# A change to a kernel

A Trainium2 kernel in raw Bass. Each change is traced through the code before it is run; then its result is given, and at the end why.

## The inputs

From the reference program:

~~~python
D_MODEL = 1024
BATCH = 1
SEQ = 256
DEPTH = 2
HEAD_DIM = 64
D_MIX = D_MODEL
D_FF = 2752
EPS = 1e-6
NEG_INF = -1e30
BLOCK = 128
CONV_CH = D_MODEL // 2
CONV_WIDTH = 31
SWA_Q_HEADS = (D_MIX - CONV_CH) // HEAD_DIM
SWA_KV_HEADS = 2
SWA_GROUP = SWA_Q_HEADS // SWA_KV_HEADS
SWA_WINDOW = 128
EVEN_IN = 2 * CONV_CH + (SWA_Q_HEADS + 2 * SWA_KV_HEADS) * HEAD_DIM
DIL_HEADS = 8
DIL_PAIRS = ((128, 1), (512, 4), (2048, 16))
POOL_CH = D_MIX - DIL_HEADS * HEAD_DIM
POOL_SIZES = (2, 4, 8, 16)
POOL_GROUP = POOL_CH // len(POOL_SIZES)
ODD_IN = 3 * DIL_HEADS * HEAD_DIM + POOL_CH
N_EVEN = (DEPTH + 1) // 2
N_ODD = DEPTH // 2
MLA_HEADS = 4
MLA_Q_RANK = 256
MLA_KV_RANK = 128
MLA_NOPE = 64
MLA_ROPE = 32
MLA_V = 64
ROPE_THETA = 10000.0
CONV_WIDTH_2 = 256
CONV_K = 3
DSA_HEADS = 4
DSA_HEAD_DIM = 64
IDX_HEADS = 8
IDX_DIM = 32
DSA_TOPK_MAX = 256
GLA_HEADS = 4
GLA_DK = 32
GLA_DV = 64
GLA_GATE_RANK = 16
GLA_TAU = 16.0
GLA_CHUNK = 64
N_BRANCH = 4
BRANCH_WIDTH = 256
def setup_inputs(seed=0):
    out = dict(first_inputs(seed))
    for name, value in second_inputs(seed + 1).items():
        if name != "x":
            out[name + "_2"] = value
    return out
def setup_inputs(seed=0):
    import zlib
    import numpy as np
    out = dict(_drawn_inputs(seed))
    spreads = {}
    factors = {'ev_ln_b': 3.139,
     'ev_q_norm_g': 4.541,
     'ev_k_norm_g': 4.591,
     'ev_sinks': 5.369,
     'od_q_norm_g': 4.733,
     'od_k_norm_g': 5.153,
     'mla_q_norm_g_2': 8.0,
     'mla_kv_norm_g_2': 5.663,
     'gla_b_gate_2': 3.865,
     'gla_norm_g_2': 3.167}
    for name, (base, spread) in spreads.items():
        noise = np.random.default_rng([zlib.crc32(name.encode()), seed]).standard_normal(out[name].shape)
        drawn = base * np.exp(spread * noise) if base else spread * noise
        out[name] = __import__('jax').numpy.asarray(drawn.astype(out[name].dtype))
    for name, factor in factors.items():
        out[name] = (out[name] * factor).astype(out[name].dtype)
    return out
~~~

## The kernel

This version passes the check below. Parts that the changes do not touch are left out, as marked.

~~~python
from contextlib import ExitStack
import numpy as np
import concourse.bass as bass
from concourse import mybir
F32 = mybir.dt.float32
F32R = mybir.dt.float32r
I32 = mybir.dt.int32
ALU = mybir.AluOpType
ACT = mybir.ActivationFunctionType
AX = mybir.AxisListType.X
D = 1024
KD = 8
S = 256
F1 = 2752
F2 = 2816
EPS = 1e-6
NEG = -1e30
TAKEN = -3e38
CH = 2048
NS = 3
NH = 2
CONV_W = 31
PAD = 32
CONSTS = {}
def _consts():
    parts = []
    def put(name, a):
        a = np.ascontiguousarray(a, dtype=np.float32).reshape(128, -1)
        CONSTS[name] = (sum(p.shape[1] for p in parts), a.shape[1])
        parts.append(a)
# ... lines 31 to 37 left out
    def both(f):
        return np.concatenate([f(d) for d in dist], axis=1)
    def hide(ok):
        return np.where(ok, 0.0, NEG)
# ... lines 42 to 51 left out
    parts[0] = first[:, 0:keep]
# ... lines 53 to 64 left out
CONST_ARRAY, KEEP, FIRST, SECOND = _consts()
class Queues:
    def __init__(self, nc, ctx):
        self.nc, self.ctx = nc, ctx
        self.q = {e: [] for e in ("pe", "act", "dve", "pool", "sp")}
        self.sem = {e: ctx.enter_context(nc.semaphore("s_" + e)) for e in ("pe", "act", "dve", "pool")}
        self.n = dict.fromkeys(self.q, 0)
        self.seen = {e: {} for e in self.q}
        self.names = {}
        self.pend = {e: [] for e in self.q}
    def waits(self, e, after):
        for a in after:
            if a is None:
                continue
            if isinstance(a, list):
                self.waits(e, a)
                continue
            s, v = a
            if self.seen[e].get(id(s), 0) < v:
                self.seen[e][id(s)] = v
                self.q[e].append(("wait", s, v))
    def op(self, e, fn, *after, sig=True):
        if self.pend[e]:
            p, self.pend[e] = self.pend[e], []
            self.waits(e, p)
        self.waits(e, after)
        if not sig:
            self.q[e].append(("op", fn, None, 0))
            return None
        self.n[e] += 1
        self.q[e].append(("op", fn, self.sem[e], 1))
        return (self.sem[e], self.n[e])
    def dma(self, e, out, src, sem, value, *after, **k):
        self.waits(e, after)
        self.q[e].append(("op", lambda g, o=out, s=src, k=k: g.dma_start(o, s, **k), sem, 16))
        return (sem, value)
    def last(self, e):
        return (self.sem[e], self.n[e]) if self.n[e] else None
    def fence(self, *more):
        t = [self.last(e) for e in ("pe", "act", "dve", "pool")] + list(more)
        for e in ("pe", "act", "dve", "pool"):
            self.pend[e] = [x for x in t if x is not None]
    def emit(self, block):
        for e, deco in (("pe", block.tensor), ("act", block.scalar), ("dve", block.vector),
                        ("pool", block.gpsimd), ("sp", block.sync)):
            items = self.q[e]
            def run(eng, items=items):
                for it in items:
                    if it[0] == "wait":
                        eng.wait_ge(it[1], it[2])
                    else:
                        ins = it[1](eng)
                        if it[2] is not None:
                            ins.then_inc(it[2], it[3])
            deco(run)
def build(nc, A, out, upto=99, frm=0):
    ctx = ExitStack()
    with ctx:
        Q = Queues(nc, ctx)
        op = Q.op
        def sb(name, shape, dt=F32, c=ctx):
            return c.enter_context(nc.sbuf_tensor(name, shape, dt))
        class Region:
            def __init__(self, t, lo, hi):
                self.t, self.at, self.hi = t, lo, hi
            def __call__(self, name, shape, c=None):
                n = int(np.prod(shape[1:]))
                v = self.t[0:shape[0], self.at:self.at + n]
                self.at += n
                assert self.at <= self.hi, (name, self.at, self.hi)
                if len(shape) == 3:
                    v = v.rearrange("p (a b) -> p a b", a=shape[1])
                if len(shape) == 4:
                    v = v.rearrange("p (a b c) -> p a b c", a=shape[1], b=shape[2])
                return v
        def sem(name):
            return ctx.enter_context(nc.semaphore(name))
        banks = [ctx.enter_context(nc.psum_tensor(f"ps{i}", [128, 512], F32)) for i in range(8)]
        free = [(i, None) for i in range(8)]
        def bank():
            i, t = free.pop(0)
            return i, banks[i], t
        def release(i, *t):
            free.append((i, list(t)))
        def mm(o, l, r, start, stop, *after, sig=None):
            return op("pe", lambda e: e.matmul(o, l, r, start=start, stop=stop), *after,
                      sig=stop if sig is None else sig)
        def mm3(o, lh, ll, rh, rl, start, stop, *after, sig=False):
            mm(o, lh, rh, start, False, *after, sig=False)
            mm(o, lh, rl, False, False, sig=False)
            return mm(o, ll, rh, False, stop, sig=sig)
        def tp(o, i, idn, *after, sig=True):
            return op("pe", lambda e: e.transpose(o, i, idn), *after, sig=sig)
        def act(o, i, f, *after, **k):
            return op("act", lambda e: e.activation(o, i, f, **k), *after)
        def cp(o, i, *after, e="dve"):
            if e == "act":
                return act(o, i, ACT.Copy, *after)
            return op(e, lambda g: g.tensor_copy(o, i), *after)
        def tt(o, a, b, f, *after, e="dve"):
            return op(e, lambda g: g.tensor_tensor(o, a, b, f), *after)
        def ts(o, a, s1, s2, f1, f2, *after, e="dve"):
            if f2 is None:
                return op(e, lambda g: g.tensor_scalar(o, a, s1, None, f1), *after)
            return op(e, lambda g: g.tensor_scalar(o, a, s1, s2, f1, f2), *after)
        def stt(o, a, s, b, f1, f2, *after):
            return op("dve", lambda g: g.scalar_tensor_tensor(out=o, in0=a, scalar=s, in1=b, op0=f1, op1=f2), *after)
        def ttr(o, a, b, scale, init, f1, f2, acc, *after):
            return op("dve", lambda g: g.tensor_tensor_reduce(out=o, in0=a, in1=b, scale=scale, scalar=init,
                                                              op0=f1, op1=f2, accum_out=acc), *after)
        def red(o, a, f, *after):
            return op("dve", lambda g: g.tensor_reduce(o, a, AX, f), *after)
        def rcp(o, a, *after):
            return op("dve", lambda g: g.reciprocal(o, a), *after)
        def memset(o, v, *after, e="pool"):
            return op(e, lambda g: g.memset(o, v), *after)
        xs = sb("xs", [128, 2, D])
        hTh = sb("hTh", [128, KD, S], F32R)
        hTl = sb("hTl", [128, KD, S], F32R)
        stage = [sb(f"stage{i}", [128, CH]) for i in range(NS)]
        whi = [sb(f"whi{i}", [128, CH], F32R) for i in range(NH)]
        wlo = [sb(f"wlo{i}", [128, CH], F32R) for i in range(NH)]
        NCC = max(FIRST, KEEP + SECOND)
        cst = sb("cst", [128, NCC])
        st8 = sb("st8", [128, 16])
        phalf = sb("phalf", [128, 32])
        gcol = sb("gcol", [128, 8, 11])
        junk = sb("junk", [128, D], mybir.dt.bfloat16)
        R2 = sb("R2", [128, S])
        dg = sb("dg", [128, 2, 128])
        def C(name, lo=0, n=None):
            o, w = CONSTS[name]
            return cst[:, o + lo:o + (w if n is None else lo + n)]
        ident = C("ident")
        s_x, s_c, s_o = sem("s_x"), sem("s_c"), sem("s_o")
        s_st = [sem(f"s_st{i}") for i in range(NS)]
        s_g = sem("s_g")
        s_par = sem("s_par")
        s_k = sem("s_k")
        Q.dma("sp", xs[:, :, :], A["x"][0].rearrange("(t p) d -> p t d", p=128), s_x, 16)
        t_c = Q.dma("sp", cst[:, 0:KEEP], A["consts"][:, 0:KEEP], s_k, 16)
        t_x = {(t, n): (s_x, 16) for t in range(2) for n in range(2)}
        t_ph = memset(phalf[:, :], -0.5)
        npar = [0]
        def par(o, src, *after):
            npar[0] += 16
            return Q.dma("act", o, src, s_par, npar[0], *after, allow_slow_non_contiguous=True)
        plan = []
        def view(c, shape):
            n = int(np.prod(shape))
            v = c[:, 0:n]
            if len(shape) == 2:
                return v.rearrange("p (a b) -> p a b", a=shape[0])
            return v
        def plan_cols(w, k0, nk, c0, nc_):
            src = w[k0 * 128:(k0 + nk) * 128, c0:c0 + nc_].rearrange("(k p) n -> p k n", p=128)
            plan.append(([(0, src, (nk, nc_))], nk * nc_))
        def plan_rows(w, rows):
            plan.append(([(i * 1024, w[r:r + 128, :], (1, 1024)) for i, r in enumerate(rows)], 1024 * len(rows)))
        def plan_up(wg, wu, F):
            c = 0
            while c < F:
                n = min(256, F - c)
                plan_cols(wg, 0, 8, c, n)
                plan_cols(wu, 0, 8, c, n)
                c += n
        def row_starts(F):
            r = [i * 128 for i in range(F // 128)]
            if F % 128:
                r.append(F - 128)
            return r
        def plan_down(w, F):
            r = row_starts(F)
            for i in range(0, len(r), 2):
                plan_rows(w, r[i:i + 2])
        def plan_x(w, c0, n):
            if n <= 256:
                plan_cols(w, 0, 8, c0, n)
            else:
                plan_cols(w, 0, 4, c0, n)
                plan_cols(w, 4, 4, c0, n)
# ... lines 246 to 251 left out
        def plan_ffn(i):
            wg, wu, wd, F = ffns[i]
            plan_up(wg, wu, F)
            plan_down(wd, F)
        ev, od = A["ev_w_in"][0], A["od_w_in"][0]
        X2 = [(0, 416), (1184, 512), (1696, 512), (2208, 440)]
        FILL = [(1, False), (3, False), (1, True), (2, False), (0, False), (3, True), (2, True), (0, True)]
        def plan_even():
            for c in (0, 256):
                plan_cols(ev, 0, 8, c, 256)
                plan_cols(ev, 0, 8, 512 + c, 256)
            plan_x(ev, 1024, 512)
            plan_x(ev, 1536, 256)
            plan_down(A["ev_w_out"][0], 1024)
        def plan_odd():
            for c in (0, 512, 1024):
                plan_x(od, c, 512)
            for c in (1536, 1792):
                plan_cols(od, 0, 8, c, 256)
            plan_down(A["od_w_out"][0], 1024)
        def plan_mixer2(l):
# ... lines 273 to 277 left out
            for n, merge in FILL:
                if merge:
                    plan_rows(A["w_branch_2"][l, n], [0, 128])
                else:
                    for c in range(4):
                        plan_cols(w2, 0, 8, 2648 + 1024 * n + 256 * c, 256)
# ... lines 284 to 287 left out
        for p in plans[frm:upto]:
            p()
        stage_free = [None] * NS
        stage_ready = {}
        half_free = [None] * NH
        split_done = {}
        nxt = {"dma": 0, "split": 0, "use": 0}
        def issue_dma():
            i = nxt["dma"]
            if i >= len(plan):
                return
            nxt["dma"] += 1
            s = i % NS
            parts, n = plan[i]
            k = stage_count[s]
            for off, src, shape in parts:
                k += 1
                dst = stage[s][:, off:off + shape[0] * shape[1]]
                if len(src.shape) == 3:
                    dst = dst.rearrange("p (a b) -> p a b", a=shape[0])
                t = Q.dma("sp", dst, src, s_st[s], 16 * k, stage_free[s])
            stage_count[s] = k
            stage_ready[i] = t
        stage_count = [0] * NS
        def issue_split():
            i = nxt["split"]
            if i >= len(plan):
                return
            nxt["split"] += 1
            s, h = i % NS, i % NH
            n = plan[i][1]
            t1 = act(whi[h][:, 0:n], stage[s][:, 0:n], ACT.Copy, stage_ready[i], half_free[h])
            t2 = tt(wlo[h][:, 0:n], stage[s][:, 0:n], whi[h][:, 0:n].bitcast(F32), ALU.subtract, t1, half_free[h])
            stage_free[s] = t2
            split_done[i] = t2
            issue_dma()
        def take():
            i = nxt["use"]
            nxt["use"] += 1
            return i, whi[i % NH], wlo[i % NH], split_done[i]
        def used(i, t):
            half_free[i % NH] = t
            issue_split()
        issue_dma()
        gsrc = [A["norm_g"][l, j] for l in range(2) for j in range(3)]
        for l in range(2):
            gsrc += [A["attn_norm_g_2"][l], A["ffn_norm_g_2"][l]]
        gfin = sb("gfin", [128, D])
        grow = gfin[0:10, :]
        for i, g in enumerate(gsrc):
            Q.dma("act", grow[i:i + 1, :], g.rearrange("(a n) -> a n", a=1), s_g, 16 * (i + 1))
        t_g = (s_g, 160)
        issue_dma()
        t_c1 = Q.dma("sp", cst[:, KEEP:FIRST], A["consts"][:, KEEP:FIRST], s_c, 16)
        for _ in range(NS - 2):
            issue_dma()
        def split_T(ps, dh, dl, t, scale=1.0):
            a = act(dh, ps, ACT.Copy, t, scale=scale)
            if scale == 1.0:
                return tt(dl, ps, dh.bitcast(F32), ALU.subtract, a)
            return stt(dl, ps, scale, dh.bitcast(F32), ALU.mult, ALU.subtract, a)
        def transposed(src, nk, dh, dl, after):
            toks = []
            for k0 in range(0, nk, 2):
                b, ps, f = bank()
                m = min(2, nk - k0)
                for j in range(m):
                    for t in range(2):
                        c = (2 * j + t) * 128
                        w = tp(ps[:, c:c + 128], src(k0 + j, t), ident, f, after(k0 + j, t), t_c,
                               sig=(j == m - 1 and t == 1))
                o = slice(k0, k0 + m)
                z = split_T(ps[:, 0:m * 256], dh[:, o, :].rearrange("p k s -> p (k s)"),
                            dl[:, o, :].rearrange("p k s -> p (k s)"), w)
                release(b, z)
                toks.append(z)
            return toks
        def power(o, a, n, *after):
            return tt(o, a, phalf[:, 0:n], ALU.pow, *after, t_ph, e="pool")
        def rms_col(tin):
            a = Q.last("act")
            for t in range(2):
                a = act(junk[:, :], xs[:, t, :], ACT.Square, tin[t, 0], tin[t, 1], a, accum_out=st8[:, t:t + 1])
            b = ts(st8[:, 2:4], st8[:, 0:2], 1.0 / D, EPS, ALU.mult, ALU.add, a)
            return power(st8[:, 4:6], st8[:, 2:4], 2, b)
        def norm_T(i, tin):
            hr = []
            for k in range(KD):
                b, ps, f = bank()
                for t in range(2):
                    w = tp(ps[:, t * 128:t * 128 + 128], xs[:, t, k * 128:k * 128 + 128], ident, f,
                           tin[t, k // 4], t_c, sig=(t == 1))
                g = gcol[:, k, i:i + 1]
                a = act(hTh[:, k, :], ps[:, 0:256], ACT.Copy, w, t_gc, scale=g)
                z = stt(hTl[:, k, :], ps[:, 0:256], g, hTh[:, k, :].bitcast(F32), ALU.mult, ALU.subtract, a)
                release(b, z)
                hr.append(z)
            tcol = rms_col(tin)
            def row():
                for t in range(2):
                    z = ts(dg[:, t, :], ident, st8[:, 4 + t:5 + t], 512.0, ALU.mult, ALU.mult, tcol)
                b, ps, f = bank()
                for t in range(2):
                    w = mm(ps[:, t * 128:t * 128 + 128], C("ones"), dg[:, t, :], True, True, f, z)
                z = cp(R2[:, :], ps[:, 0:256], w)
                release(b, z)
                return z
            return hr, tcol, row
        R22 = R2[:, :].unsqueeze(1).broadcast_to([128, 2, S])
        def two(x):
            return x.rearrange("p (a s) -> p a s", a=2)
        def up_tile(ps, c0, wh, wl, w_cols, col, sd, hready, f):
            wvh, wvl = view(wh, (8, w_cols)), view(wl, (8, w_cols))
            for k in range(8):
                t = mm3(ps[:, c0:c0 + 256], wvh[:, k, col:col + 128], wvl[:, k, col:col + 128],
                        hTh[:, k, :], hTl[:, k, :], k == 0, k == 7, f, sd, hready[k], sig=(k == 7))
            return t
        def x_cols(n, hready):
            bb = [bank(), bank()]
            nk = 8 if n <= 256 else 4
            for c in range(8 // nk):
                i, wh, wl, sd = take()
                vh, vl = view(wh, (nk, n)), view(wl, (nk, n))
                toks = []
                for t in range(2):
                    sl = slice(t * 128, t * 128 + 128)
                    for kk in range(nk):
                        k = c * nk + kk
                        tk = mm3(bb[t][1][:, 0:n], hTh[:, k, sl], hTl[:, k, sl], vh[:, kk, :], vl[:, kk, :],
                                 k == 0, k == 7, bb[t][2], sd, hready[k], sig=(kk == nk - 1))
                    toks.append(tk)
                used(i, toks[-1])
            return [(bb[t][0], bb[t][1], toks[t]) for t in range(2)]
        def by_token(o, ps, t, *after, e="act"):
            if e == "act":
                return act(o, ps, ACT.Copy, *after, scale=st8[:, 4 + t:5 + t])
            return ts(o, ps, st8[:, 4 + t:5 + t], None, ALU.mult, None, *after)
        def down(parts, coef, xfree=None):
            bb = [[bank() for n in range(2)] for t in range(2)]
            nk = len(parts)
            for k0 in range(0, nk, 2):
                i, wh, wl, sd = take()
                for n in range(2):
                    for t in range(2):
                        for k in range(k0, min(nk, k0 + 2)):
                            h, lo, sl, tk = parts[k]
                            c = (k - k0) * 1024 + n * 512
                            w = mm3(bb[t][n][1][:, :], h[sl, t * 128:t * 128 + 128], lo[sl, t * 128:t * 128 + 128],
                                    wh[sl, c:c + 512], wl[sl, c:c + 512], k == 0, k == nk - 1,
                                    bb[t][n][2], sd, tk, sig=(k == nk - 1 or (t == 1 and n == 1 and k % 2 == 1)))
                        bb[t][n] = (bb[t][n][0], bb[t][n][1], bb[t][n][2], w)
                used(i, w)
            toks = {}
            for n in range(2):
                for t in range(2):
                    b, ps, _, w = bb[t][n]
                    o = xs[:, t, n * 512:(n + 1) * 512]
                    if coef == 1.0:
                        z = tt(o, ps[:, :], o, ALU.add, w)
                    else:
                        z = stt(o, ps[:, :], coef, o, ALU.mult, ALU.add, w)
                    release(b, z)
                    toks[t, n] = z
            return toks
        everyrow = slice(0, 128)
        def ffn(i, gl, tin, coef):
            F = ffns[i][3]
            nf = len(row_starts(F))
            with ExitStack() as c:
                fh = sb(f"fh{i}", [128, 22, S], F32R, c)
                fl = sb(f"fl{i}", [128, 22, S], F32R, c)
                sg = [sb(f"sg{i}_{j}", [128, 2 * S], c=c) for j in range(2)]
                hr, tcol, row = norm_T(gl, tin)
                tR = None
                parts = []
                sg_free = [None, None]
                f = 0
                col = 0
                while col < F:
                    n = min(256, F - col)
                    offs = [0, 128] if n == 256 else [0, n - 128]
                    bb = [bank(), bank()]
                    i0, wh, wl, sd = take()
                    for j in range(2):
                        tg = up_tile(bb[j][1], 0, wh, wl, n, offs[j], sd, hr, bb[j][2])
                    used(i0, tg)
                    if tR is None:
                        tR = row()
                    i0, wh, wl, sd = take()
                    tu = []
                    for j in range(2):
                        tu.append(up_tile(bb[j][1], 256, wh, wl, n, offs[j], sd, hr, None))
                    used(i0, tu[1])
                    for j in range(2):
                        b, ps, _ = bb[j]
                        s = sg[f % 2]
                        m = tt(two(s[:, :]), two(ps[:, :]), R22, ALU.mult, tu[j], sg_free[f % 2], tR)
                        release(b, m)
                        a = act(s[:, 0:256], s[:, 0:256], ACT.Silu, m)
                        m = tt(s[:, 0:256], s[:, 0:256], s[:, 256:512], ALU.mult, a)
                        h = act(fh[:, f, :], s[:, 0:256], ACT.Copy, m)
                        lo = tt(fl[:, f, :], s[:, 0:256], fh[:, f, :].bitcast(F32), ALU.subtract, h)
                        sg_free[f % 2] = lo
                        sl = slice(64, 128) if (n != 256 and j == 1) else everyrow
                        parts.append((fh[:, f, :], fl[:, f, :], sl, lo))
                        f += 1
                    col += n
                assert f == nf
                r = down(parts, coef)
            return r
        def run(*gens):
            gens = [g for g in gens]
            while gens:
                for g in list(gens):
                    try:
                        next(g)
                    except StopIteration:
                        gens.remove(g)
        def heads_T(dst, d, H, src, after, scale=None, e="act"):
            toks = []
            for h0 in range(0, H, 2):
                b, ps, f = bank()
                m = min(2, H - h0)
                for j in range(m):
                    for t in range(2):
                        c = (2 * j + t) * 128
                        w = tp(ps[0:d, c:c + 128], src(h0 + j, t), ident, f, after, t_c,
                               sig=(j == m - 1 and t == 1))
                o = dst[:, h0:h0 + m, :].rearrange("p h s -> p (h s)")
                if e == "act":
                    k = {} if scale is None else {"scale": scale}
                    z = act(o, ps[0:d, 0:m * 256], ACT.Copy, w, **k)
                elif scale is None:
                    z = cp(o, ps[0:d, 0:m * 256], w)
                else:
                    z = ts(o, ps[0:d, 0:m * 256], scale, None, ALU.mult, None, w)
                release(b, z)
                toks.append(z)
            return toks
        def attention(name, al, H, qT, kT, vN, mask, scale, ready, dst, sink=None, mult=None):
# ... lines 528 to 603 left out
            return done
        def head_norm(name, al, src, H, d, after, sq=None):
            if sq is None:
                sq = al(name + "_sq", [128, 2, H * d])
            r = al(name + "_r", [128, 2, H])
            a = act(sq[:, :, :], src, ACT.Square, after)
            z = red(r[:, :, :], sq[:, :, :].rearrange("p t (h d) -> p t h d", h=H), ALU.add, a)
            z = ts(r[:, :, :], r[:, :, :], 1.0 / d, EPS, ALU.mult, ALU.add, z)
            rf = r[:, :, :].rearrange("p t h -> p (t h)")
            return r, power(rf, rf, 2 * H, z)
        def even_mixer(gl, tin):
            with ExitStack() as c:
                hr, tcol, row = norm_T(gl, tin)
                Q.fence()
                def sbc(name, shape):
                    return sb(name, shape, c=c)
# ... lines 620 to 624 left out
                vr = sb("ev_vr", [128, 4], c=c)
                tR = None
                qkv = sb("ev_qkv", [128, 2, 768], c=c)
                qT = sb("ev_qT", [64, 8, S], c=c)
# ... lines 629 to 639 left out
                Q.waits("act", fenced)
                par(cwr[0:31, :], A["ev_conv_w"][0])
                par(cwr[31:32, :], A["ev_conv_b"])
                par(cwr[32:33, :], A["ev_ln_g"])
                par(cwr[33:34, :], A["ev_ln_b"])
                par(qg[:, 0:1], A["ev_q_norm_g"][0].rearrange("(p a) -> p a", a=1))
                par(qg[:, 1:2], A["ev_k_norm_g"][0].rearrange("(p a) -> p a", a=1))
                tpar = par(sk[:, :], A["ev_sinks"].broadcast_to([128, 8]))
                b, ps, f = bank()
                for j in range(4):
                    w = tp(ps[:, j * 34:(j + 1) * 34], cwr[:, j * 128:(j + 1) * 128], ident[0:34, 0:34], f, tpar, t_c)
                tcw = cp(cw[:, :, :].rearrange("p a b -> p (a b)"), ps[:, 0:136], w)
                release(b, tcw)
                tch = ts(cw[:, :, 0:31], cw[:, :, 0:31], 0.5, None, ALU.mult, None, tcw)
                du = [None] * 4
                for j0 in (0, 2):
                    bb = [bank(), bank()]
                    for c0 in (0, 256):
                        i0, wh, wl, sd = take()
                        tl = [up_tile(bb[j][1], c0, wh, wl, 256, j * 128, sd, hr, bb[j][2]) for j in range(2)]
                        used(i0, tl[1])
                        if tR is None:
                            tR = row()
                    for j in range(2):
                        z = tt(two(th[j][:, :]), two(bb[j][1][:, :]), R22, ALU.mult, tl[j], du[j], tR)
                        release(bb[j][0], z)
                        a = act(th[j][:, 256:512], th[j][:, 256:512], ACT.Tanh, z, scale=0.5)
                        du[j0 + j] = stt(u[:, j0 + j, PAD:], th[j][:, 256:512], 1.0, th[j][:, 0:256], ALU.add, ALU.mult, a)
                def conv():
                    cur = [None] * 4
                    for k in range(CONV_W):
                        o0 = PAD - (CONV_W - 1) + k
                        for j in range(4):
                            src = u[:, j, o0:o0 + S]
                            if k == 0:
                                cur[j] = ts(acc[:, j, :], src, cw[:, j, 0:1], cw[:, j, 31:32], ALU.mult, ALU.add,
                                            du[j], tch, z0)
                            else:
                                cur[j] = stt(acc[:, j, :], src, cw[:, j, k:k + 1], acc[:, j, :], ALU.mult, ALU.add,
                                             cur[j])
                        if k % 2 == 0:
# ... lines 681 to 684 left out
                    yield
                    z = tt(acc[:, :, :], acc[:, :, :], ps[:, 0:256].unsqueeze(1).broadcast_to([128, 4, 256]),
                           ALU.subtract, w)
                    release(b, z)
                    a = act(sq[:, :, :], acc[:, :, :], ACT.Square, z)
# ... lines 690 to 750 left out
        def odd_mixer(gl, tin):
            with ExitStack() as c:
                hr, tcol, row = norm_T(gl, tin)
                Q.fence()
                def sbc(name, shape):
                    return sb(name, shape, c=c)
# ... lines 757 to 767 left out
                zs = [memset(u[:, :, 0:16], 0.0), memset(w1[0][:, :, 0:16], 0.0), memset(w1[1][:, :, 0:16], 0.0)]
                Q.waits("act", list(Q.pend["act"]))
                par(pw[:, :, :], A["od_pool_w"][0].rearrange("g c j -> c g j"))
                par(psc[:, :], A["od_pool_scale"][0].rearrange("(g p) -> p g", p=128))
# ... lines 772 to 854 left out
        def rope_tables(cs, sn, c):
            pi_ = sb("rp_i", [128, 2], I32, c)
            pf = sb("rp_f", [128, 2], c=c)
            w = [sb(f"rp_w{i}", [128, 2, 16], c=c) for i in range(4)]
            tpar = par(pi_[:, :], A["positions_2"][0].rearrange("(t p) -> p t", p=128))
            z = cp(pf[:, :], pi_[:, :], tpar)
            for t in range(2):
                z = ts(w[0][:, t, :], C("invf"), pf[:, t:t + 1], None, ALU.mult, None, z, t_c)
            magic = 12582912.0
            z = ts(w[1][:, :, :], w[0][:, :, :], 1.0 / (2 * np.pi), magic, ALU.mult, ALU.add, z)
            z = ts(w[1][:, :, :], w[1][:, :, :], -magic, None, ALU.add, None, z)
            c1 = 6.28125
            c2 = float(np.float32(np.round((2 * np.pi - c1) * 2 ** 20) / 2 ** 20))
            c3 = float(2 * np.pi - c1 - c2)
            for k in (c1, c2, c3):
                z = stt(w[0][:, :, :], w[1][:, :, :], -k, w[0][:, :, :], ALU.mult, ALU.add, z)
            top = 3.1415925
            z = ts(w[0][:, :, :], w[0][:, :, :], top, -top, ALU.min, ALU.max, z)
            a = act(sn, w[0][:, :, :], ACT.Sin, z)
            z = ts(w[2][:, :, :], w[0][:, :, :], -1.0, None, ALU.mult, None, z)
            z = tt(w[2][:, :, :], w[2][:, :, :], w[0][:, :, :], ALU.max, z)
            z = ts(w[3][:, :, :], w[2][:, :, :], -1.0, float(np.pi / 2), ALU.mult, ALU.add, z)
            return act(cs, w[3][:, :, :], ACT.Sin, z, a)
        def mixer2(l, gl, tin, csn, t_rope):
            P = f"m{l}_"
            with ExitStack() as c:
                hr, tcol, row = norm_T(gl, tin)
                Q.fence()
                W0 = 416
                nat = sb(P + "nat", [128, 2, 1880], c=c)
                G = sb(P + "G", [128, 32, S], c=c)
                bh = sb(P + "bh", [128, 8, S], F32R, c)
                bl = sb(P + "bl", [128, 8, S], F32R, c)
                cvw = sb(P + "cvw", [128, 2, 3], c=c)
                gup = sb(P + "gup", [16, 128], c=c)
                gbg = sb(P + "gbg", [128, 1], c=c)
                gng = sb(P + "gng", [128, 64], c=c)
                qng = sb(P + "qng", [128, 2], c=c)
                kng = sb(P + "kng", [128, 1], c=c)
                SCR = 12032
                scr = sb(P + "scr", [128, SCR], c=c)
                R_DSA, R_GLA = (0, 6112), (6112, SCR)
                Q.waits("act", list(Q.pend["act"]))
                if l == 0:
                    Q.dma("act", cst[:, KEEP:KEEP + SECOND], A["consts"][:, FIRST:FIRST + SECOND], s_c, 32, t_c1)
                tc2 = (s_c, 32)
                for t in range(2):
                    par(cvw[:, t, :], A["conv_w_2"][l][:, t * 128:(t + 1) * 128].rearrange("k p -> p k"))
                par(gup[:, :], A["gla_w_gate_up_2"][l])
                par(gbg[:, :], A["gla_b_gate_2"][l].rearrange("(p a) -> p a", a=1))
                par(gng[:, :], A["gla_norm_g_2"][l].rearrange("(a n) -> a n", a=1).broadcast_to([128, 64]))
                par(qng[:, :], A["mla_q_norm_g_2"][l].rearrange("(k p) -> p k", p=128))
                tpar = par(kng[:, :], A["mla_kv_norm_g_2"][l].rearrange("(p a) -> p a", a=1))
                tn = {}
                at = 0
                for g, (c0, n) in enumerate(X2):
                    q0 = x_cols(n, hr)
                    for t in range(2):
                        z = by_token(nat[:, t, at:at + n], q0[t][1][:, 0:n], t, q0[t][2], tcol, e="act" if t else "dve")
                        release(q0[t][0], z)
                        tn[g, t] = z
                    at += n
                tnat = [tn[k] for k in tn]
                def N(a, b, t=None):
                    return nat[:, :, W0 + a:W0 + b] if t is None else nat[:, t, W0 + a:W0 + b]
                res = {}
                def gates():
                    tR = row()
                    if True:
                        cT, y = G[:, 0:2, :], G[:, 2:4, :]
# ... lines 925 to 928 left out
                        for g in range(3):
                            i0, wh, wl, sd = take()
                            b, ps, f = bank()
                            for j in range(2):
                                w = up_tile(ps, 256 * j, wh, wl, 256, j * 128, sd, hr, f)
                            used(i0, w)
                            bks.append((b, ps[:, :].rearrange("p (a s) -> p a s", a=2), w))
# ... lines 936 to 990 left out
                def finish(n, o, do):
                    res[n] = transposed(lambda k, t: o[:, t, k * 128:(k + 1) * 128], 2, bh[:, 2 * n:2 * n + 2, :],
                                        bl[:, 2 * n:2 * n + 2, :], lambda k, t: do[t])
                def causal(t):
                    off = CONSTS["causal"][0]
                    return cst[:, off + 128 * t:off + 128 * t + 128 * (t + 1)]
                def mla():
                    if True:
                        cc = Region(scr, 0, SCR)
                        wq = cc(P + "wq", [128, 2, 384])
                        wkv = cc(P + "wkv", [128, 512])
                        Q.waits("act", list(Q.pend["act"]))
                        par(wq, A["mla_w_q_up_2"][l].rearrange("(k p) n -> p k n", p=128))
                        tpw = par(wkv, A["mla_w_kv_up_2"][l])
# ... lines 1005 to 1049 left out
                        def b4(x):
                            return x.unsqueeze(1).broadcast_to([128, 4, 16])
# ... lines 1052 to 1149 left out
                def gla():
                    if True:
                        cc = Region(scr, *R_GLA)
                        B = {}
                        def buf(n, shape=(128, S)):
                            B[n] = cc(P + "g_" + n, list(shape))
                            return B[n]
# ... lines 1157 to 1301 left out
                        for t in range(2):
                            ov = o[:, t, :].rearrange("p (h e) -> p h e", h=4)
                            z = tt(ov, ov, r[:, t, :].unsqueeze(2).broadcast_to([128, 4, 64]), ALU.mult, tr, z)
                            z = tt(ov, ov, gng[:, :].unsqueeze(1).broadcast_to([128, 4, 64]), ALU.mult, z, tpar)
                        z = tt(o[:, :, :], o[:, :, :], og[:, :, :], ALU.mult, z)
                        yield
                        finish(3, o, [z, z])
                def one_by_one():
                    left["gla"] = True
                    def counted():
                        yield from gla()
                        left["gla"] = False
                    other = counted()
                    for _ in dsa():
                        next(other, None)
                        yield
                    for _ in other:
# ... lines 1319 to 1322 left out
                run(gates(), one_by_one())
                last_pe = Q.last("pe")
                parts = []
                for q4 in range(4):
                    src = G[:, 8 + 2 * q4:8 + 2 * q4 + 2, :].rearrange("p a s -> p (a s)")
                    hh = bh[:, 2 * q4:2 * q4 + 2, :].rearrange("p a s -> p (a s)")
                    ll = bl[:, 2 * q4:2 * q4 + 2, :].rearrange("p a s -> p (a s)")
                    a = act(hh, src, ACT.Copy, res["acc", q4], last_pe, scale=0.5)
                    z = stt(ll, src, 0.5, hh.bitcast(F32), ALU.mult, ALU.subtract, a)
                    parts += [(bh[:, 2 * q4 + j, :], bl[:, 2 * q4 + j, :], everyrow, z) for j in range(2)]
                r = down(parts, 1.0)
            return r
        for _ in range(NH):
            issue_split()
        b, ps, f = bank()
        for k in range(8):
            w = tp(ps[:, 16 * k:16 * k + 10], grow[:, k * 128:k * 128 + 128], ident[0:10, 0:10], f, t_g, t_c)
        t_gc = cp(gcol[:, :, 0:10], ps[:, 0:128].rearrange("p (k g) -> p k g", k=8)[:, :, 0:10], w, e="act")
        release(b, t_gc)
        rope = sb("rope", [128, 2, 2, 16])
        cs, sn = rope[:, 0], rope[:, 1]
        cr = ctx.enter_context(ExitStack())
        t_rope = rope_tables(cs, sn, cr)
        fin = stage[0][:, :].rearrange("p (t d) -> p t d", t=2)
        t_gf = par(gfin[:, :], A["final_norm_g_2"].rearrange("(a n) -> a n", a=1).broadcast_to([128, D]), t_gc)
        t = t_x
        stages = [lambda t: ffn(0, 0, t, 0.5), lambda t: even_mixer(1, t), lambda t: ffn(1, 2, t, 0.5),
                  lambda t: ffn(2, 3, t, 0.5), lambda t: odd_mixer(4, t), lambda t: ffn(3, 5, t, 0.5)]
        for l in range(2):
            stages += [lambda t, l=l: mixer2(l, 6 + 2 * l, t, (cs, sn), t_rope),
                       lambda t, l=l: ffn(4 + l, 7 + 2 * l, t, 1.0)]
        for s in stages[frm:upto]:
            t = s(t)
        src, done = xs, [[t[h, 0], t[h, 1]] for h in range(2)]
        if upto >= len(stages):
            tcol = rms_col(t)
            src = fin
            done = [[stt(fin[:, h, :], xs[:, h, :], st8[:, 4 + h:5 + h], gfin[:, :], ALU.mult, ALU.mult, tcol, t_gf)]
                    for h in range(2)]
        for h in range(2):
            Q.dma("act", out[0].rearrange("(t p) d -> p t d", p=128)[:, h, :], src[:, h, :], s_o, 16 * (h + 1), done[h])
        Q.waits("act", [(s_o, 32)])
        if upto < len(stages):
            Q.waits("sp", [x for x in stage_ready.values()][-NS:])
        block = ctx.enter_context(nc.Block())
        Q.emit(block)
def kernel(**inputs):
    import numpy as _np
    import concourse.bacc as _bacc
# ... lines 1372 to 1374 left out
    arrays, A = {}, {}
    given = dict(inputs)
    given["consts"] = CONST_ARRAY
    for name, a in given.items():
        a = _np.ascontiguousarray(a)
        arrays[f"in_{name}"] = a
        A[name] = nc.dram_tensor(f"in_{name}", a.shape, _mybir.dt.from_np(a.dtype), kind="ExternalInput").ap()
    out = nc.dram_tensor("out_0", (1, S, D), F32, kind="ExternalOutput").ap()
# ... lines 1383 to 1386 left out
~~~

## The check

Each version is built for the chip and then run in the instruction-level simulator with its race detector on. The run must end, and the outputs must be finite and agree with the reference within bounds. A version can fail by a data race, a semaphore race, a deadlock, NaN or inf, wrong values, a read of memory that it has not written, or a refusal by the build. The simulator fills memory that was never written with NaN and refuses most reads of bytes that still belong to an earlier tile. The race detector takes semaphore waits and drains, with what follows from them, as order. Queue order serves between TensorE's matmuls and transposes, except in the row-tile case below; on another engine it does not order a compute instruction's write after an earlier compute instruction's read, whatever the distance. It also counts as data races, when nothing orders them, two engines on one PSUM bank and 32-partition quadrant, reads included; two matmuls from different row tiles of one tiling mode into one bank and quadrant; and two Pool instructions in which different Q7 cores both read or both write the same 16 partitions, the cores being counted from each operand's start partition. A wait on an engine's compute instruction covers its earlier compute instructions. Most reads of SBUF or PSUM bytes last written under another tensor's name are refused, padding included.

## Change 1, to the kernel above

~~~diff
--- before.py
+++ after.py
@@ -139,11 +139,22 @@
                 return v
         def sem(name):
             return ctx.enter_context(nc.semaphore(name))
-        banks = [ctx.enter_context(nc.psum_tensor(f"ps{i}", [128, 512], F32)) for i in range(8)]
+        PS = ctx.enter_context(nc.psum_tensor("ps", [128, 8, 512], F32))
+        banks = [PS[:, i, :] for i in range(8)]
         free = [(i, None) for i in range(8)]
         def bank():
             i, t = free.pop(0)
             return i, banks[i], t
+        def pair(bb):
+            i = bb[0][0]
+            return PS[:, i:i + 2, :]
+        def bank2():
+            at = {i: n for n, (i, _) in enumerate(free)}
+            i = min((i for i in at if i % 2 == 0 and i + 1 in at), key=lambda i: max(at[i], at[i + 1]))
+            bb = [free[at[j]] for j in (i, i + 1)]
+            for x in bb:
+                free.remove(x)
+            return [(j, banks[j], t) for j, t in bb]
         def release(i, *t):
             free.append((i, list(t)))
         def mm(o, l, r, start, stop, *after, sig=None):
@@ -190,7 +201,7 @@
         phalf = sb("phalf", [128, 32])
         gcol = sb("gcol", [128, 8, 11])
         junk = sb("junk", [128, D], mybir.dt.bfloat16)
-        R2 = sb("R2", [128, S])
+        R2 = sb("R2", [128, 2 * S])
         dg = sb("dg", [128, 2, 128])
         def C(name, lo=0, n=None):
             o, w = CONSTS[name]
@@ -316,8 +327,9 @@
             nxt["split"] += 1
             s, h = i % NS, i % NH
             n = plan[i][1]
-            t1 = act(whi[h][:, 0:n], stage[s][:, 0:n], ACT.Copy, stage_ready[i], half_free[h])
-            t2 = tt(wlo[h][:, 0:n], stage[s][:, 0:n], whi[h][:, 0:n].bitcast(F32), ALU.subtract, t1, half_free[h])
+            for a, b in ((0, n // 2), (n // 2, n)):
+                t1 = act(whi[h][:, a:b], stage[s][:, a:b], ACT.Copy, stage_ready[i], half_free[h])
+                t2 = tt(wlo[h][:, a:b], stage[s][:, a:b], whi[h][:, a:b].bitcast(F32), ALU.subtract, t1, half_free[h])
             stage_free[s] = t2
             split_done[i] = t2
             issue_dma()
@@ -325,15 +337,25 @@
             i = nxt["use"]
             nxt["use"] += 1
             return i, whi[i % NH], wlo[i % NH], split_done[i]
+        later = []
         def used(i, t):
             half_free[i % NH] = t
             issue_split()
+            for g in list(later):
+                if next(g, "end") == "end":
+                    later.remove(g)
+        def flush():
+            for g in list(later):
+                for _ in g:
+                    pass
+                later.remove(g)
         issue_dma()
         gsrc = [A["norm_g"][l, j] for l in range(2) for j in range(3)]
         for l in range(2):
             gsrc += [A["attn_norm_g_2"][l], A["ffn_norm_g_2"][l]]
-        gfin = sb("gfin", [128, D])
-        grow = gfin[0:10, :]
+        rope = sb("rope", [128, 2, 2, 16])
+        cr = ctx.enter_context(ExitStack())
+        grow = sb("grow", [10, D], c=cr)
         for i, g in enumerate(gsrc):
             Q.dma("act", grow[i:i + 1, :], g.rearrange("(a n) -> a n", a=1), s_g, 16 * (i + 1))
         t_g = (s_g, 160)
@@ -389,11 +411,12 @@
                 b, ps, f = bank()
                 for t in range(2):
                     w = mm(ps[:, t * 128:t * 128 + 128], C("ones"), dg[:, t, :], True, True, f, z)
-                z = cp(R2[:, :], ps[:, 0:256], w)
+                z = cp(R2[:, :].rearrange("p (a s) -> p a s", a=2), ps[:, 0:256].unsqueeze(1).broadcast_to([128, 2, 256]), w)
                 release(b, z)
                 return z
             return hr, tcol, row
-        R22 = R2[:, :].unsqueeze(1).broadcast_to([128, 2, S])
+        R22 = R2[:, :].rearrange("p (a s) -> p a s", a=2)
+        R24 = R2[:, :].unsqueeze(1).broadcast_to([128, 2, 2 * S])
         def two(x):
             return x.rearrange("p (a s) -> p a s", a=2)
         def up_tile(ps, c0, wh, wl, w_cols, col, sd, hready, f):
@@ -456,42 +479,45 @@
             with ExitStack() as c:
                 fh = sb(f"fh{i}", [128, 22, S], F32R, c)
                 fl = sb(f"fl{i}", [128, 22, S], F32R, c)
-                sg = [sb(f"sg{i}_{j}", [128, 2 * S], c=c) for j in range(2)]
+                sg = [sb(f"sg{i}_{j}", [128, 2, 2 * S], c=c) for j in range(2)]
                 hr, tcol, row = norm_T(gl, tin)
                 tR = None
-                parts = []
+                parts = [None] * nf
                 sg_free = [None, None]
+                def post(bb, f, n, w, s, k):
+                    m = tt(s[:, :, :], pair(bb), R24, ALU.mult, w, sg_free[k], tR)
+                    release(bb[0][0], m)
+                    release(bb[1][0], m)
+                    a = act(s[:, :, 0:256], s[:, :, 0:256], ACT.Silu, m)
+                    yield
+                    m = tt(s[:, :, 0:256], s[:, :, 0:256], s[:, :, 256:512], ALU.mult, a)
+                    h = act(fh[:, f:f + 2, :], s[:, :, 0:256], ACT.Copy, m)
+                    lo = tt(fl[:, f:f + 2, :], s[:, :, 0:256], fh[:, f:f + 2, :].bitcast(F32), ALU.subtract, h)
+                    sg_free[k] = lo
+                    for j in range(2):
+                        sl = slice(64, 128) if (n != 256 and j == 1) else everyrow
+                        parts[f + j] = (fh[:, f + j, :], fl[:, f + j, :], sl, lo)
                 f = 0
                 col = 0
                 while col < F:
                     n = min(256, F - col)
                     offs = [0, 128] if n == 256 else [0, n - 128]
-                    bb = [bank(), bank()]
+                    bb = bank2()
                     i0, wh, wl, sd = take()
                     for j in range(2):
                         tg = up_tile(bb[j][1], 0, wh, wl, n, offs[j], sd, hr, bb[j][2])
                     used(i0, tg)
+                    i0, wh, wl, sd = take()
+                    for j in range(2):
+                        tu = up_tile(bb[j][1], 256, wh, wl, n, offs[j], sd, hr, None)
                     if tR is None:
                         tR = row()
-                    i0, wh, wl, sd = take()
-                    tu = []
-                    for j in range(2):
-                        tu.append(up_tile(bb[j][1], 256, wh, wl, n, offs[j], sd, hr, None))
-                    used(i0, tu[1])
-                    for j in range(2):
-                        b, ps, _ = bb[j]
-                        s = sg[f % 2]
-                        m = tt(two(s[:, :]), two(ps[:, :]), R22, ALU.mult, tu[j], sg_free[f % 2], tR)
-                        release(b, m)
-                        a = act(s[:, 0:256], s[:, 0:256], ACT.Silu, m)
-                        m = tt(s[:, 0:256], s[:, 0:256], s[:, 256:512], ALU.mult, a)
-                        h = act(fh[:, f, :], s[:, 0:256], ACT.Copy, m)
-                        lo = tt(fl[:, f, :], s[:, 0:256], fh[:, f, :].bitcast(F32), ALU.subtract, h)
-                        sg_free[f % 2] = lo
-                        sl = slice(64, 128) if (n != 256 and j == 1) else everyrow
-                        parts.append((fh[:, f, :], fl[:, f, :], sl, lo))
-                        f += 1
+                    k = (f // 2) % 2
+                    later.append(post(bb, f, n, tu, sg[k], k))
+                    used(i0, tu)
+                    f += 2
                     col += n
+                flush()
                 assert f == nf
                 r = down(parts, coef)
             return r
@@ -657,9 +683,9 @@
                     for c0 in (0, 256):
                         i0, wh, wl, sd = take()
                         tl = [up_tile(bb[j][1], c0, wh, wl, 256, j * 128, sd, hr, bb[j][2]) for j in range(2)]
+                        if tR is None and c0:
+                            tR = row()
                         used(i0, tl[1])
-                        if tR is None:
-                            tR = row()
                     for j in range(2):
                         z = tt(two(th[j][:, :]), two(bb[j][1][:, :]), R22, ALU.mult, tl[j], du[j], tR)
                         release(bb[j][0], z)
@@ -891,9 +917,9 @@
                 gng = sb(P + "gng", [128, 64], c=c)
                 qng = sb(P + "qng", [128, 2], c=c)
                 kng = sb(P + "kng", [128, 1], c=c)
-                SCR = 12032
+                SCR = 12320
                 scr = sb(P + "scr", [128, SCR], c=c)
-                R_DSA, R_GLA = (0, 6112), (6112, SCR)
+                R_DSA, R_GLA = (0, 6240), (6240, SCR)
                 Q.waits("act", list(Q.pend["act"]))
                 if l == 0:
                     Q.dma("act", cst[:, KEEP:KEEP + SECOND], A["consts"][:, FIRST:FIRST + SECOND], s_c, 32, t_c1)
@@ -1332,19 +1358,16 @@
                     parts += [(bh[:, 2 * q4 + j, :], bl[:, 2 * q4 + j, :], everyrow, z) for j in range(2)]
                 r = down(parts, 1.0)
             return r
-        for _ in range(NH):
-            issue_split()
         b, ps, f = bank()
         for k in range(8):
             w = tp(ps[:, 16 * k:16 * k + 10], grow[:, k * 128:k * 128 + 128], ident[0:10, 0:10], f, t_g, t_c)
         t_gc = cp(gcol[:, :, 0:10], ps[:, 0:128].rearrange("p (k g) -> p k g", k=8)[:, :, 0:10], w, e="act")
         release(b, t_gc)
-        rope = sb("rope", [128, 2, 2, 16])
+        for _ in range(NH):
+            issue_split()
         cs, sn = rope[:, 0], rope[:, 1]
-        cr = ctx.enter_context(ExitStack())
         t_rope = rope_tables(cs, sn, cr)
         fin = stage[0][:, :].rearrange("p (t d) -> p t d", t=2)
-        t_gf = par(gfin[:, :], A["final_norm_g_2"].rearrange("(a n) -> a n", a=1).broadcast_to([128, D]), t_gc)
         t = t_x
         stages = [lambda t: ffn(0, 0, t, 0.5), lambda t: even_mixer(1, t), lambda t: ffn(1, 2, t, 0.5),
                   lambda t: ffn(2, 3, t, 0.5), lambda t: odd_mixer(4, t), lambda t: ffn(3, 5, t, 0.5)]
@@ -1352,11 +1375,15 @@
             stages += [lambda t, l=l: mixer2(l, 6 + 2 * l, t, (cs, sn), t_rope),
                        lambda t, l=l: ffn(4 + l, 7 + 2 * l, t, 1.0)]
         for s in stages[frm:upto]:
+            if s is not stages[0]:
+                cr.close()
             t = s(t)
         src, done = xs, [[t[h, 0], t[h, 1]] for h in range(2)]
         if upto >= len(stages):
+            src = fin
+            gfin = stage[1][:, 0:D]
+            t_gf = par(gfin, A["final_norm_g_2"].rearrange("(a n) -> a n", a=1).broadcast_to([128, D]), stage_free)
             tcol = rms_col(t)
-            src = fin
             done = [[stt(fin[:, h, :], xs[:, h, :], st8[:, 4 + h:5 + h], gfin[:, :], ALU.mult, ALU.mult, tcol, t_gf)]
                     for h in range(2)]
         for h in range(2):
~~~

### Trace

1. The hunks, in order.
   - PSUM: eight tensors `ps0..ps7` become one `PS` [128, 8, 512]. `banks` are its slices. `pair` and `bank2` are new.
   - `R2` grows from 256 to 512 columns.
   - `issue_split`: each chunk is split in two halves (ACT copy, DVE subtract).
   - `later`, `flush`: deferred generators, advanced from `used`.
   - `gfin` becomes `grow` [10, D] inside `cr`; `rope` and `cr` are created earlier.
   - `row`: writes R2 twice over by a broadcast read. `R22` is redefined and `R24` added.
   - `ffn`: `sg` is doubled; the epilogue handles two tiles at once as generator `post`; `row()` comes after the up tiles.
   - `even_mixer`: `row()` comes at c0 = 256, before `used`.
   - `mixer2`: SCR 12032 to 12320, with regions (0, 6240) and (6240, 12320).
   - Tail: the first splits follow `t_gc`; `cr.close()` comes before each stage but the first; `gfin` becomes `stage[1][:, 0:D]`, loaded at the end.

2. PSUM layout. `PS` takes 8 x 512 x 4 = 16384 bytes per partition, the whole PSUM. `PS[:, i, :]` starts at byte 2048·i, exactly bank i, so every matmul output (at most 512 columns) stays in one bank. `pair` yields [128, 2, 512] over banks i and i+1. Is a two-bank read legal on VectorE? The Trainium skill's page on advanced details says that TRN2 can read several PSUM banks with one instruction. In `tt(s[:, :, :], pair(bb), R24, ...)` only one tensor input lies in PSUM, within the limit of the PSUM page. R24 is SBUF with a zero step, and all three shapes are [128, 2, 512].

3. `bank2` by hand. At the first ffn trip all eight banks are in `free` (the gcol bank and those of `norm_T` are released). Candidates are even i with i+1 present; the pair whose later entry is oldest is taken. `free.remove(x)` compares tuples whose first integers are unique, so it removes the right one. In trip 1 two banks are held and `row()` pops and releases a third. `used(i0, tu)` then runs the first step of `post`, which releases both banks with token m. So no more than three are out at once, and trip 2, a middle trip and trip 11 each find a whole pair. Each gate tile waits on `bb[j][2]`; the up tile passes None but follows in the same bank on the PE. The pair is always adjacent and even-first, as `pair` needs.

4. Accumulation bits. Gate j writes columns 0:256 with `start` at k = 0; the up tile starts in the same bank only after the gate group has ended, so clearing the bank's bits harms no open group. DVE reads the pair after `tu`, the last up tile of j = 1, whose completion covers j = 0 since matmuls complete in order. Next-trip matmuls go to another pair, or wait on m. No bank has two engines on it at once.

5. `post` over trips. Trip 1: k = 0, f = 0; `later` gets the generator; `used(i0, tu)` issues a split, then the pair multiply and Silu. Trip 2's gate `used` resumes it: multiply, Copy into `fh[:, 0:2, :]`, subtract into fl, `sg_free[0] = lo`, and it ends and is removed. Trip 3 uses `sg[0]`; `sg_free[0]` is evaluated when its first step runs, after that assignment. Does the overwrite of sg follow ACT's read? lo waits on h, the ACT copy, so yes. `bb, f, n, w, s, k` are arguments, so the later `f += 2` does not disturb them. `tR` is a closure variable and is set before the append. Trip 11 for F = 2752 has n = 192, offsets [0, 64], f = 20; `flush()` completes it, f becomes 22 = nf, and every `parts` entry is filled before `down`. The slice 64:128 still falls on j = 1 only.

6. In-place DVE and ACT hazards in `post`. Silu waits on m; the second multiply waits on a; h waits on that multiply; lo waits on h. Read-after-write from the first DVE multiply to the second is covered because a itself waited on m. Every link has a semaphore.

7. R2. The copy writes [128, 2, 256] from PSUM with a zero middle step, so both halves exist before `R22` or `R24` reads. Does DVE overwrite R2 before an older DVE read of it has ended? The copy waits on w, whose dg write waits on tcol, which goes back through Pool, DVE and ACT to `tin`, DVE tokens later than every old reader. In `even_mixer` at j0 = 0 the row is built on trip c0 = 256, before its first use in the j loop. The left-out uses of R2 cannot be judged here.

8. Half splits. n is 2048, 1536, 1664, 1760 and the like, all even. `half_free[h]` is passed to both engines. `stage_free[s]` is the last DVE subtract; it waited on the second ACT copy, which covers the first. `split_done` covers both halves.

9. Deadlock by the new order? Every token passed is returned by an operation already appended, generators included, so each wait points backwards in issue order. For example, the PE gate of trip 2 needs a split issued at trip 1's gate `used`. The move of `t_gc` before the splits only needs t_g and t_c, both DMAs issued earlier. No cycle can form.

10. `cr` and reuse. `rope` lies below `grow` and the `rp_*` tensors; no persistent tensor is allocated above them. `close()` runs before `even_mixer`, after ffn 0's own stack has closed; repeated closing is harmless. Are grow or rp still in use when their bytes are rewritten? `norm_T` writes only persistent tensors; then `Q.fence()` makes each engine wait for the last of all four, covering the transposes of grow and the Sin operations. Their DMAs were waited on by t_g and tpar. The lines that define `fenced` are left out. Later ffns have no fence, with sg now wider: the first sg write waits on tu and tR, hence on the PE, on ACT's norm copies and on Pool's tcol, all later than the previous stage's work. The fh write follows that through m.

11. Space. ffn 0: 87584 persistent without cst and rope, plus 256, plus about 4624 in cr, plus 53248, gives 145712 plus cst. mixer2: before, 1024 less for R2, 4096 for gfin and about 528 of rp; now scr is 1152 more. The net is 1152 + 1024 - 4096 - 528 = -2448 bytes, so the largest printed stage shrinks. DSA gets 6240 against 6112 and GLA 6080 against 5920, so the Region asserts only loosen.

12. Final gain. `t_gf` loads `stage[1]` after all three `stage_free` tokens. By then every chunk has been split, so no SP load is pending, and those tokens cover both readers. Does s_par meet a mixed increment? The rope wait of 16 is followed on ACT by Sin before any further par, and the last load comes after ffn 5 on data that depends on all earlier par waits. The final wait is on the complete sum. `fin` is `stage[0]`, disjoint, and is written after tcol.

13. Weighing. No step leads to a failure. The riskiest new access is the two-bank read `pair(bb)`, closed by `tu` before it and by m in both `release` calls after it. What remains open is left-out code touching R2 or the bank slices, and the builder's acceptance of one eight-bank PSUM tensor. The forecast is a pass.

Verdict before the run: it passes the check (chance of passing: 87 in 100).

### Result

The version passed the check.

## Why change 1 passed

A near version was refused by the build:

~~~text
AssertionError: ran out of SBUF while allocating tensor m0_scr (dt.float32[128, 12032]); need 48128B, have 48028B (base=181316, top=229344)
  line 1376, in build: t = s(t)
  line 1373, in <lambda>: stages += [lambda t, l=l: mixer2(l, 6 + 2 * l, t, (cs, sn), t_rope),
  line 916, in mixer2: scr = sb(P + "scr", [128, SCR], c=c)
  line 126, in sb: return c.enter_context(nc.sbuf_tensor(name, shape, dt))
~~~

From that version to this one (the hunks that bear on the fault; one other is left out):

~~~diff
--- before.py
+++ after.py
@@ -350,6 +354,7 @@
         for l in range(2):
             gsrc += [A["attn_norm_g_2"][l], A["ffn_norm_g_2"][l]]
-        gfin = sb("gfin", [128, D])
-        grow = gfin[0:10, :]
+        rope = sb("rope", [128, 2, 2, 16])
+        cr = ctx.enter_context(ExitStack())
+        grow = sb("grow", [10, D], c=cr)
         for i, g in enumerate(gsrc):
             Q.dma("act", grow[i:i + 1, :], g.rearrange("(a n) -> a n", a=1), s_g, 16 * (i + 1))
@@ -913,7 +918,7 @@
                 qng = sb(P + "qng", [128, 2], c=c)
                 kng = sb(P + "kng", [128, 1], c=c)
-                SCR = 12032
+                SCR = 12320
                 scr = sb(P + "scr", [128, SCR], c=c)
-                R_DSA, R_GLA = (0, 6112), (6112, SCR)
+                R_DSA, R_GLA = (0, 6240), (6240, SCR)
                 Q.waits("act", list(Q.pend["act"]))
                 if l == 0:
@@ -1361,10 +1366,7 @@
         for _ in range(NH):
             issue_split()
-        rope = sb("rope", [128, 2, 2, 16])
         cs, sn = rope[:, 0], rope[:, 1]
-        cr = ctx.enter_context(ExitStack())
         t_rope = rope_tables(cs, sn, cr)
         fin = stage[0][:, :].rearrange("p (t d) -> p t d", t=2)
-        t_gf = par(gfin[:, :], A["final_norm_g_2"].rearrange("(a n) -> a n", a=1).broadcast_to([128, D]), t_gc)
         t = t_x
         stages = [lambda t: ffn(0, 0, t, 0.5), lambda t: even_mixer(1, t), lambda t: ffn(1, 2, t, 0.5),
@@ -1374,9 +1376,13 @@
                        lambda t, l=l: ffn(4 + l, 7 + 2 * l, t, 1.0)]
         for s in stages[frm:upto]:
+            if s is not stages[0]:
+                cr.close()
             t = s(t)
         src, done = xs, [[t[h, 0], t[h, 1]] for h in range(2)]
         if upto >= len(stages):
+            src = fin
+            gfin = stage[1][:, 0:D]
+            t_gf = par(gfin, A["final_norm_g_2"].rearrange("(a n) -> a n", a=1).broadcast_to([128, D]), stage_free)
             tcol = rms_col(t)
-            src = fin
             done = [[stt(fin[:, h, :], xs[:, h, :], st8[:, 4 + h:5 + h], gfin[:, :], ALU.mult, ALU.mult, tcol, t_gf)]
                     for h in range(2)]
~~~

The change could most easily have broken on SBUF space in `mixer2`. The near version fails there: `m0_scr` needs 48128 bytes and 48028 are left below top 229344, so it is 100 bytes short. Its `R2` had already grown by 1024 bytes; without that growth 49052 bytes would be left, a spare of 924, and 924 - 1024 = -100.

The passing version asks for more, `SCR = 12320`, or 49280 bytes, yet fits. It drops the lasting `gfin` (4096 bytes), puts `grow` and the rope temporaries in `cr`, and runs `cr.close()` before every stage but the first, which frees the temporaries' about 528 bytes too. By these sizes the base falls to about 176692 and about 3372 bytes stay spare.

Reuse of the freed bytes is ordered by `Q.fence()` in `even_mixer`, after a `norm_T` that writes only lasting tensors. The final gain goes into `stage[1]` behind all of `stage_free`.

The deciding rule is the message's: allocations may not pass the top. The Trainium skill's SBUF page gives about 208 KiB usable after the DMA scratch, while the builder's top is 229344 bytes, almost 224 KiB; the message does not show whether its base already counts that scratch, and the message governs here.

The trace in hindsight. The forecast was right. Step 11 decided it: its net of 1152 + 1024 - 4096 - 528 = -2448 is about right, and with the 924 bytes spare before the change it gives the about 3372 left now. Steps 10 and 12 closed the reuse that pays for this space.



Step 7 left unprinted users of `R2` open, and step 10 named the unprinted definition of `fenced`. The result settles for the simulator that neither breaks, and that the builder accepts one eight-bank `PS` with the two-bank read; a run on the chip is not run.

To carry over. When a change enlarges a lasting buffer, re-add the bytes of the stage with the largest scratch tensor. Where space is won by closing an allocation scope early, check that a wait on the old users precedes the first write to the reused bytes.
